# A change to a kernel

A Trainium2 kernel in raw Bass. Each change is traced through the code before it is run; then its result is given, and at the end why.

## The inputs

From the reference program:

~~~python
D_MODEL = 1024
BATCH = 1
SEQ = 512
DEPTH = 2
SSM_HEADS = 32
SSM_HEAD_DIM = 64
D_INNER = SSM_HEADS * SSM_HEAD_DIM
SSM_GROUPS = 4
D_STATE = 128
CONV_WIDTH = 4
CHUNK = 128
CONV_DIM = D_INNER + 2 * SSM_GROUPS * D_STATE
ATT_HEADS = 8
ATT_KV_HEADS = 2
ATT_HEAD_DIM = 128
ATT_WIDTH = ATT_HEADS * ATT_HEAD_DIM
IDX_HEADS = 8
IDX_DIM = 64
TOPK_MAX = 256
Q_BLOCK = 128
PEER_HEADS = 8
N_KEYS = 128
N_EXPERTS = N_KEYS * N_KEYS
PEER_TOPK = 16
PEER_QDIM = 256
PEER_BLOCK = 64
PLE_DIM = 256
ROPE_THETA = 10000.0
EPS = 1e-6
SPLITS = [D_INNER, CONV_DIM, SSM_HEADS, ATT_WIDTH, ATT_KV_HEADS * ATT_HEAD_DIM,
          ATT_KV_HEADS * ATT_HEAD_DIM, IDX_HEADS * IDX_DIM, IDX_DIM, IDX_HEADS, 2 * D_MODEL]
kernel_name = "hybrid_ssd_dsa_peer_block"
~~~

The reference program's inputs, by name, type and shape:

~~~text
x: float32 [1, 512, 1024]
p: float32 [2, 1, 512, 256]
positions: int32 [1, 512]
norm_mix: float32 [2, 1024]
w_in: float32 [2, 1024, 9320]
conv_w: float32 [2, 3072, 4]
conv_b: float32 [2, 3072]
dt_bias: float32 [2, 32]
a_log: float32 [2, 32]
d_skip: float32 [2, 32]
ssm_norm: float32 [2, 2048]
q_norm: float32 [2, 128]
k_norm: float32 [2, 128]
w_branch: float32 [2, 3072, 1024]
w_out: float32 [2, 1024, 1024]
norm_ffn: float32 [2, 1024]
peer_wq: float32 [2, 1024, 2048]
peer_keys: float32 [2, 8, 2, 128, 128]
peer_u: float32 [2, 16384, 1024]
peer_v: float32 [2, 16384, 1024]
norm_ple: float32 [2, 1024]
w_ple_gate: float32 [2, 1024, 1024]
w_ple_proj: float32 [2, 256, 1024]
~~~

## The kernel

This version passes the check below. Parts that the changes do not touch are left out, as marked.

~~~python
from contextlib import ExitStack, contextmanager
import numpy as np
import concourse.bass as bass
from concourse import mybir
F32, F32R, BF16 = mybir.dt.float32, mybir.dt.float32r, mybir.dt.bfloat16
I32, U32 = mybir.dt.int32, mybir.dt.uint32
ACT = mybir.ActivationFunctionType
ALU = mybir.AluOpType
AX = mybir.AxisListType
P = 128
D_MODEL, SEQ, DEPTH = 1024, 512, 2
KT = D_MODEL // P
NT = SEQ // P
SSM_HEADS, HEAD_P, GROUPS = 32, 64, 4
D_INNER = SSM_HEADS * HEAD_P
D_STATE, CONV_W = 128, 4
R_HEADS = SSM_HEADS // GROUPS
GW = D_INNER // GROUPS
CONV_TILES = GW // P + 2
ATT_HEADS, KV_HEADS, ATT_D = 8, 2, 128
REP = ATT_HEADS // KV_HEADS
IDX_HEADS, IDX_D, TOPK = 8, 64, 128
PEER_HEADS, N_KEYS, PEER_K, PEER_QD = 8, 128, 16, 256
PLE = 256
EPS = 1e-6
BIG, GONE = -1e30, -3e38
UNIT = 1024
U_IDX, U_ATT, U_SSM, U_GATES, U_OUT, U_WQ = 5, 10, CONV_TILES + 8, 2 * KT, KT, 2 * PEER_HEADS
GATE_AT = (4, 4, 4, 4)
GATE_BUFS = 4
NB = 4
BLOCKS = N_KEYS // NB
EARLY = N_KEYS // 2
U_PLE = 2 + KT
U_USED = U_IDX + KV_HEADS * U_ATT + GROUPS * U_SSM + U_GATES + U_OUT + U_WQ + 2 * N_KEYS + U_PLE
RAW_SLOTS, SLOTS = 2, 8
U_PAD = -U_USED % SLOTS
U_LAYER = U_USED + U_PAD
# ... lines 39 to 44 left out
N_PAR, N_NORMS = _at, 3 * KT
CST, _at = {}, 0
ROPE = ATT_D // 2 + IDX_D // 2
# ... lines 48 to 50 left out
N_CST = _at
MAGIC = 12582912.0
TWO_PI = [6.28125, 0.0019350051879882812, 3.0199159819e-07]
GRP = 32
N_GRP = SEQ // GRP
TB = 4
STEPS = 32
FILLS = STEPS * TB // GRP
ROWS = 4
U_LOOP = 8
class Tally:
    def __init__(self):
        self.n, self.terms = 0, None
    def next(self, k=1):
        self.n += k
        return self.now()
    def now(self):
        return self.n if self.terms is None else self.terms + self.n
class Channel:
    every = []
    def __init__(self, sem, name, depth=1):
        self.ready, self.free, self.depth = sem(name + "_ready"), sem(name + "_free"), depth
        self.tallies = {}
        Channel.every.append(self)
    def _tally(self, who):
        if who not in self.tallies:
            self.tallies[who] = Tally()
        return self.tallies[who]
    def to_write(self, who="writer"):
        return self._tally(who).next()
    def to_read(self, who):
        return self._tally(who).next()
    def all_read(self, who="writer"):
        t = self._tally(who)
        return t.n + self.depth if t.terms is None else t.terms + (t.n + self.depth)
    def slot(self, who="writer"):
        return (self._tally(who).n - 1) % self.depth
@contextmanager
def repeat(engine, count, per):
    with engine.Fori(0, count) as i:
        kept = [(t, d, t.n, t.terms) for t, d in per]
        for t, d, _, terms in kept:
            t.terms = i * d if terms is None else terms + i * d
        yield i
        for t, d, n, terms in kept:
            assert t.n - n == d, (t.n - n, d)
            t.n, t.terms = n + count * d, terms
def build(nc, w, params, cst, pos, x, p_emb, keys, gates_dram, early_dram, mix_dram, out, depth):
    ctx = ExitStack()
    with ctx:
        names = set()
        def sb(name, shape, dt=F32, stack=ctx):
            assert name not in names, name
            names.add(name)
            return stack.enter_context(nc.sbuf_tensor(name, shape, dt))
        def sem(name):
            return ctx.enter_context(nc.semaphore(name))
# ... lines 108 to 119 left out
        phase = ExitStack()
# ... lines 121 to 129 left out
        OFF = [P * j * (j + 1) // 2 for j in range(NT)]
        bias = sb("bias", [P, P * NT * (NT + 1) // 2], BF16, stack=mix)
        phase = ExitStack()
# ... lines 133 to 144 left out
        phase = ExitStack()
        over = ExitStack()
# ... lines 147 to 155 left out
        over = ExitStack()
# ... lines 157 to 160 left out
        phase = ExitStack()
        over = ExitStack()
# ... lines 163 to 168 left out
        over = ExitStack()
# ... lines 170 to 173 left out
        over = ExitStack()
        xs_t = sb("xs_t", [P, 2, SEQ], stack=over)
        over.close()
        dd = sb("dd", [P, 2, SEQ], stack=phase)
        prev = sb("prev", [P, GW], stack=phase)
        sss = sb("sss", [P, NT], stack=phase)
        phase.close()
        mix.close()
        peer = ExitStack()
        sel_t = sb("sel_t", [P, 3, SEQ], stack=peer)
        early = sb("early", [P, 2, SEQ], stack=peer)
        phase = ExitStack()
        pq_t = sb("pq_t", [P, 2 * PEER_HEADS, SEQ], stack=phase)
        key_sb = sb("key_sb", [P, 2 * PEER_HEADS, N_KEYS], stack=phase)
        ps = sb("ps", [P, 2 * PEER_HEADS, N_KEYS], stack=phase)
        cand = sb("cand", [P, PEER_HEADS, PEER_K * PEER_K], stack=phase)
# ... lines 190 to 199 left out
        phase = ExitStack()
        gbuf = sb("gbuf", [P, 2, N_KEYS, GRP], stack=phase)
        rows = sb("rows", [P, ROWS, 2, TB, N_KEYS], stack=phase)
        phase.close()
        phase = ExitStack()
        g_in = sb("g_in", [P, 2, N_GRP, NB, GRP], stack=phase)
        gel = sb("gel", [P, 2, SEQ], stack=phase)
        back = sb("back", [P, 2, NB, SEQ], stack=phase)
        e_hi, e_lo = (sb(n, [P, 2, NB, SEQ], F32R, stack=phase) for n in ("e_hi", "e_lo"))
        phase.close()
        peer.close()
        phase = ExitStack()
        pad = sb("ple_pad", [P, 5 * SEQ + 3 * NT * ROPE + 2 * NT], stack=phase)
        pf = sb("pf", [P, 2, SEQ], stack=phase)
        p_hi, p_lo = sb("p_hi", [P, 2, SEQ], F32R, stack=phase), sb("p_lo", [P, 2, SEQ], F32R, stack=phase)
        pp = sb("pp", [P, KT, SEQ], stack=phase)
        pg = sb("pg", [P, 2, SEQ], stack=phase)
        phase.close()
        bk = [ctx.enter_context(nc.psum_tensor(f"bank{b}", [P, 512], F32)) for b in range(8)]
        Channel.every = []
        bank_free = [sem(f"bank{b}_free") for b in range(8)]
        to_act, to_dve = ([sem(f"bank{b}_{n}") for b in range(8)] for n in ("to_act", "to_dve"))
# ... lines 222 to 227 left out
        x_new = sem("x_new")
# ... lines 229 to 236 left out
        scores = Channel(sem, "scores", 4)
        probs, probs_n = sem("probs"), sem("probs_n")
        p_turn = Channel(sem, "p_turn", 2)
        a_chan = Channel(sem, "a_chan")
# ... lines 241 to 246 left out
        xdec = Channel(sem, "xdec")
        state = Channel(sem, "state")
        y_sq, y_sqd, y_root, y_norm = sem("y_sq"), sem("y_sqd"), sem("y_root"), sem("y_norm")
        s_chan, s_high = Channel(sem, "s_chan"), sem("s_high")
# ... lines 251 to 261 left out
        back_landed = [sem("back_landed0"), sem("back_landed1")]
        gelus, e_prod, e_high = Channel(sem, "gelus", 2), sem("e_prod"), sem("e_high")
        e_chan = Channel(sem, "e_chan", 2 * NB)
        p_in, p_high, p_split, pp_done = sem("p_in"), sem("p_high"), sem("p_split"), sem("pp_done")
        pg_chan = Channel(sem, "pg_chan", 2)
        out_done = sem("out_done")
        Z_BANKS = (7, 6, 7, 4)
        GATE_BANKS = (0, 4, 1, 5)
        block = ctx.enter_context(nc.Block())
        @block.sync
        def _(sp):
            sp.dma_start(cs[:], cst).then_inc(cst_in, 16)
            sp.dma_start(pos_i[:], pos).then_inc(pos_in, 16)
# ... lines 275 to 279 left out
            with sp.Fori(0, depth * U_LAYER // RAW_SLOTS - 1) as i:
                for s in range(RAW_SLOTS):
                    sp.wait_ge(units.ready, i * RAW_SLOTS + (s + 1))
                    sp.dma_start(w_raw[:, s], w[i * RAW_SLOTS + (s + RAW_SLOTS)]).then_inc(raw_in[s], 16)
            sp.wait_ge(x_new, 3 * KT * depth)
            sp.dma_start(out, x_res[:]).then_inc(out_done, 16)
            sp.wait_ge(out_done, 16)
# ... lines 287 to 296 left out
            def split(n):
                units.to_write()
                s = units.slot()
                pool.wait_ge(raw_in[n % RAW_SLOTS], raw_tally[n % RAW_SLOTS].next(16))
                pool.wait_ge(units.free, units._tally("writer").now())
                pool.tensor_tensor(w_hi[:, s], w_raw[:, n % RAW_SLOTS], zeros, ALU.add)
                pool.drain()
                pool.tensor_tensor(w_lo[:, s], w_raw[:, n % RAW_SLOTS], w_hi[:, s].bitcast(F32),
                                   ALU.subtract).then_inc(units.ready, 1)
# ... lines 306 to 324 left out
        def _(pe):
# ... lines 326 to 332 left out
            W, A = (w_hi, w_lo), (h_hi, h_lo)
            THREE = ((0, 0), (0, 1), (1, 0))
            used, due = [0], [0]
            def take(n=1):
                due[0], used[0] = due[0] + used[0], n
                slots = []
                for _ in range(n):
                    pe.wait_ge(units.ready, units.to_read("pe"))
                    slots.append(units.slot("pe"))
                return slots[0] if n == 1 else slots
            def hand_back(mm):
                if due[0]:
                    mm.then_inc(units.free, due[0])
                due[0] = 0
            def settle():
                pe.drain().then_inc(units.free, due[0] + used[0])
                due[0] = used[0] = 0
            def fill(b):
                pe.wait_ge(bank_free[b], n_fill[b].next())
                return bk[b]
            h_seen = [KT]
            def h_ready(k):
                if k >= h_seen[0]:
                    pe.wait_ge(hid.ready, hid.to_read("pe"))
                    h_seen[0] = k + 1
            def rows_of(o, s, at, n, k, j, first, last):
                h_ready(k)
                for q, (a, b) in enumerate(THREE):
                    mm = pe.matmul(o, A[b][:, k, j * P:(j + 1) * P], W[a][:, s, at:at + n],
                                   start=first and q == 0, stop=last and q == 2)
                    if q == 0:
                        hand_back(mm)
                return mm
            def cols_of(o, s, at, act, first, last):
                for q, (a, b) in enumerate(THREE):
                    mm = pe.matmul(o, W[a][:, s, at:at + P], act[b], start=first and q == 0, stop=last and q == 2)
                    if q == 0:
                        hand_back(mm)
                return mm
            def token_rows(b0, n_units, per, n, reader):
                for u in range(n_units):
                    s = take()
                    for j in range(NT):
                        o = fill(b0 + j) if u == 0 else bk[b0 + j]
                        for kk in range(per):
                            k = per * u + kk
                            mm = rows_of(o[:, 0:n], s, kk * n, n, k, j, k == 0, k == KT - 1)
                        if u == n_units - 1:
                            mm.then_inc(reader[b0 + j], 1)
            def channel_tile(b, reader):
                s = take()
                o = fill(b)
                for k in range(KT):
                    h_ready(k)
                    mm = cols_of(o[:], s, k * P, (A[0][:, k], A[1][:, k]), k == 0, k == KT - 1)
                mm.then_inc(reader[b], 1)
            def branch(chan, a_parts):
                pe.wait_ge(chan.ready, chan.to_read("pe"))
                for u in range(4):
                    s = take()
                    for mmi in range(2):
                        b = 6 + mmi
                        o = fill(b)
                        for k in range(4):
                            mm = cols_of(o[:], s, (mmi * 4 + k) * P, (a_parts[0][:, k], a_parts[1][:, k]), k == 0, k == 3)
                        mm.then_inc(to_dve[b], 1)
                pe.drain().then_inc(chan.free, 1)
            def norm():
                o = fill(0)
                for m in range(KT):
                    pe.wait_ge(squares.ready, squares.to_read("pe"))
                    mm = pe.matmul(o[:], ones, sq[:, m % 2], start=m == 0, stop=m == KT - 1)
                    mm.then_inc(squares.free, 1)
                pe.drain().then_inc(to_act[0], 1)
            def turn(b, tiles, reader):
                o = fill(b)
                for i, t in enumerate(tiles):
                    mm = pe.transpose(o[:, i * P:(i + 1) * P], t, ident)
                mm.then_inc(reader[b], 1)
# ... lines 412 to 415 left out
            for L in range(depth):
# ... lines 417 to 445 left out
                for g in range(KV_HEADS):
# ... lines 447 to 455 left out
                    for s in range(len(steps) + 3):
# ... lines 457 to 461 left out
                        if 0 <= s - 2 < len(steps):
                            h, j = steps[s - 2]
                            pe.wait_ge(probs_n, t_pn.next())
                            b = 2 + s % 2
                            o = fill(b)
                            for i in range(j + 1):
                                mm = pe.transpose(o[:, i * P:(i + 1) * P], sc[:, (s - 2) % 4, i * P:(i + 1) * P], ident)
                            mm.then_inc(to_act[b], 1)
                            pe.drain().then_inc(scores.free, 1)
                        if 0 <= s - 3 < len(steps):
                            h, j = steps[s - 3]
                            pe.wait_ge(p_turn.ready, p_turn.to_read("pe"))
                            o = fill(4 + h % 2) if j == 0 else bk[4 + h % 2]
                            for i in range(j + 1):
                                mm = pe.matmul(o[:, j * P:(j + 1) * P], v_sb[:, i], p_t[:, (s - 3) % 2, i * P:(i + 1) * P],
                                               start=i == 0, stop=i == j)
                            mm.then_inc(p_turn.free, 1)
                            if j == NT - 1:
                                pe.drain().then_inc(to_act[4 + h % 2], 1)
                    branch(a_chan, (a_hi, a_lo))
                def z_quarters(first, n):
                    for i in range(first, first + n):
                        j, u = i // 4, i % 4
                        b = Z_BANKS[j]
                        o = fill(b) if u == 0 else bk[b]
                        for k in (2 * u, 2 * u + 1):
                            mm = rows_of(o[:], z_slots[u], k % 2 * 512, 512, k, j, k == 0, k == KT - 1)
                    if u == 3:
                        mm.then_inc(to_act[b], 1)
                for g in range(GROUPS):
                    for n in range(CONV_TILES + 2):
# ... lines 493 to 533 left out
                            (pe.drain() if q == R_HEADS - 1 else mm).then_inc(mt.free, 1)
                    pe.wait_ge(btok_done, t_btok.next())
                    for c in range(NT - 1):
                        pe.wait_ge(xdec.ready, xdec.to_read("pe"))
                        o = fill(6)
                        pe.matmul(o[:], b_tok[:, c], acc[:, 0], start=True, stop=True).then_inc(to_dve[6], 1)
                        pe.drain().then_inc(xdec.free, 1)
                        if c < 2:
                            z_quarters(12 + 2 * c, 2)
                        pe.wait_ge(state.ready, state.to_read("pe"))
                        o = fill(7)
                        pe.matmul(o[:], c_t[:, (c + 1) * P:(c + 2) * P], prev[:], start=True, stop=True)\
                          .then_inc(to_dve[7], 1)
                        pe.drain().then_inc(state.free, 1)
                    if g < GROUPS - 1:
                        channel_tile(0, to_act)
                    else:
                        pe.drain().then_inc(hid.free, 1)
                    pe.wait_ge(y_norm, t_ynorm.next())
                    for i in range(4):
# ... lines 554 to 565 left out
                def key_scores(j):
                    for q in range(4):
                        o = fill(q)
                        for i in range(4):
                            n = 4 * q + i
                            mm = pe.matmul(o[:, i * P:(i + 1) * P], pq_t[:, n, j * P:(j + 1) * P], key_sb[:, n],
                                           start=True, stop=True)
                        mm.then_inc(to_act[q], 1)
# ... lines 574 to 608 left out
                for early_ones in (True, False):
                  with repeat(pe, BLOCKS // 4, [(units._tally("pe"), (2 if early_ones else 4) * NB),
# ... lines 611 to 613 left out
                    for b2 in range(2):
# ... lines 615 to 618 left out
                        for half in range(2):
                            for part in (range(NB - 1), range(NB - 1, NB)):
                                for mi in range(4):
                                    o = fill(4 + mi) if part[0] == 0 else bk[4 + mi]
                                    for e in part:
                                        if half == 0 and mi == 0:
                                            pe.wait_ge(e_chan.ready, e_chan.to_read("pe"))
                                        mm = cols_of(o[:], slots[e], (4 * half + mi) * P,
                                                     (e_hi[:, b2, e], e_lo[:, b2, e]), e == 0, e == NB - 1)
                                    if part[0] == NB - 1:
                                        mm.then_inc(to_dve[4 + mi], 1)
                        pe.drain().then_inc(e_chan.free, NB)
                    settle()
                pe.drain().then_inc(hid.free, 1)
                norm()
                pe.wait_ge(p_split, L + 1)
                for u in range(2):
                    s = take()
                    for i in range(4):
                        o = fill(i)
                        for k in range(2):
                            mm = cols_of(o[:], s, (i * 2 + k) * P, (p_hi[:, k], p_lo[:, k]), k == 0, k == 1)
                        mm.then_inc(to_act[i], 1)
                h_seen[0] = 0
                for m in range(KT):
                    channel_tile(m % 4, to_act)
                pe.drain().then_inc(hid.free, 1)
                if U_PAD:
                    take(U_PAD)
                settle()
        @block.scalar
        def _(act):
            def full(b):
                act.wait_ge(to_act[b], n_act[b].next())
                return bk[b]
            t = {n: Tally() for n in ("x", "hf", "dt", "adt", "ss", "apair", "sc", "pt", "taps", "dd", "ysq", "yss",
                                      "gate", "prod", "g_out0", "g_out1", "early0", "early1",
                                      "gate_out0", "gate_out1")}
            def norm():
                if t["x"].n == 0 and L == 0 and not t["hf"].n:
                    act.wait_ge(x_in, 16)
                    fresh = False
                else:
                    fresh = True
                for m in range(KT):
                    if fresh:
                        act.wait_ge(x_new, t["x"].next())
                    act.wait_ge(squares.free, squares.to_write())
                    act.activation(sq[:, m % 2], x_res[:, m], ACT.Square).then_inc(squares.ready, 1)
                o = full(0)
                act.activation(rs[:], o[:], ACT.Sqrt, bias=EPS, scale=1.0 / D_MODEL).then_inc(rs_root, 1)
                act.drain().then_inc(bank_free[0], 1)
                act.wait_ge(hid.free, hid.to_write("act"))
                for m in range(KT):
                    act.wait_ge(hf_done, t["hf"].next())
                    act.activation(h_hi[:, m], hf[:, m % 2], ACT.Copy).then_inc(hh_done, 1)
# ... lines 675 to 678 left out
            for L in range(depth):
                def par(name, a=0, b=None, L=L):
                    lo, hi = PAR[name]
                    lo, hi = lo + a, hi if b is None else lo + b
                    return pn[:, L, lo:hi] if hi <= N_NORMS else pr[:, lo - N_NORMS:hi - N_NORMS]
                n_gate = [0]
                def put_gate(b, buf):
                    n, s = n_gate[0], n_gate[0] % 2
                    o = full(b)
                    act.wait_ge(gate_out[s], t[f"gate_out{s}"].next(16))
                    act.activation(buf[:, s], o[:], ACT.Sigmoid).then_inc(bank_free[b], 1)
                    act.drain()
                    act.dma_start(mix_dram[L, n], buf[:, s]).then_inc(gate_out[s], 16)
                    n_gate[0] += 1
                def gates_gone():
                    for s in range(2):
                        act.wait_ge(gate_out[s], t[f"gate_out{s}"].now() + 16)
# ... lines 696 to 728 left out
                for g in range(KV_HEADS):
# ... lines 730 to 746 left out
                    for s in range(len(steps) + 3):
                        if s < len(steps):
                            h, j = steps[s]
                            q, wd = s % 4, (j + 1) * P
                            act.wait_ge(scores.ready, scores.to_read("act"))
                            act.activation(sc[:, q, 0:wd], sc[:, q, 0:wd], ACT.Exp, bias=mx[:, q, 1:2],
                                           scale=ATT_D ** -0.5, accum_out=sm[:, q, 0:1]).then_inc(probs, 1)
                        if 0 <= s - 2 < len(steps):
                            h, j = steps[s - 2]
                            b = 2 + s % 2
                            o = full(b)
                            act.wait_ge(p_turn.free, p_turn.to_write())
                            act.activation(p_t[:, (s - 2) % 2, 0:(j + 1) * P], o[:, 0:(j + 1) * P], ACT.Copy)\
                               .then_inc(p_turn.ready, 1)
                            act.drain().then_inc(bank_free[b], 1)
                        if 0 <= s - 3 < len(steps) and steps[s - 3][1] == NT - 1:
                            h = steps[s - 3][0]
                            if h == 0:
                                act.wait_ge(a_chan.free, a_chan.to_write("act"))
                            o = full(4 + h % 2)
                            act.activation(a_hi[:, h], o[:], ACT.Copy).then_inc(a_high, 1)
                for g in range(GROUPS):
                    for n in range(CONV_TILES + 1):
                        if n < CONV_TILES:
                            i = g * CONV_TILES + n
                            o = full(n % 4)
                            if n == 0:
                                act.wait_ge(s_chan.free, s_chan.to_write("act"))
                            act.drain()
                            act.activation(acc[:, n % 2], o[:], ACT.Identity, bias=par("conv_b", i, i + 1),
                                           scale=par("conv_w", i * CONV_W + 3, i * CONV_W + 4)).then_inc(tap0, 1)
                        if n >= 1:
                            m = n - 1
                            act.wait_ge(taps, t["taps"].next())
                            act.wait_ge(conv_out.free, conv_out.to_write())
                            dst = b_t[:] if m == 0 else c_t[:] if m == 1 else xs_t[:, m % 2]
                            act.activation(dst, acc[:, m % 2], ACT.Silu).then_inc(conv_out.ready, 1)
# ... lines 784 to 788 left out
                    def silu_z(j):
                        o = full(Z_BANKS[j])
                        act.activation(sz[:, j], o[:], ACT.Silu).then_inc(sz_done, 1)
                        act.drain().then_inc(bank_free[Z_BANKS[j]], 1)
# ... lines 793 to 829 left out
                def put_early(tile, n):
                    o = full(4 + n % 2)
                    act.wait_ge(early_out[n % 2], t[f"early{n % 2}"].next(16))
                    act.activation(early[:, n % 2], o[:], ACT.Gelu).then_inc(bank_free[4 + n % 2], 1)
                    act.drain()
                    act.dma_start(early_dram[L, tile], early[:, n % 2]).then_inc(early_out[n % 2], 16)
                def key_scores():
                    act.wait_ge(ps_done.free, ps_done.to_write())
                    for q in range(4):
                        o = full(q)
                        mm = act.activation(ps[:, 4 * q:4 * q + 4].rearrange("p a b -> p (a b)"), o[:], ACT.Copy)
                        if q == 3:
                            mm.then_inc(ps_done.ready, 1)
                        act.drain().then_inc(bank_free[q], 1)
# ... lines 844 to 879 left out
                def load(b2, block, with_early):
                    act.wait_ge(g_load.free, g_load.to_write())
                    act.dma_start(g_in[:, b2], gd[block]).then_inc(g_landed[b2], 16)
                    if with_early:
                        act.dma_start(back[:, b2], ed[block]).then_inc(back_landed[b2], 16)
                def high(b2, e, value):
                    act.wait_ge(e_prod, t["prod"].next())
                    act.wait_ge(e_chan.free, e_chan.to_write("act"))
                    act.activation(e_hi[:, b2, e], value, ACT.Copy).then_inc(e_high, 1)
                def pair(i, first, was_early, ahead, early_ahead):
                    for b2 in range(2):
                        for e in range(NB + 1):
                            if was_early:
                                if e < NB:
                                    high(b2, e, back[:, b2, e])
                                continue
                            if e < NB:
                                o = full(e)
                                act.wait_ge(gelus.free, gelus.to_write())
                                act.activation(gel[:, e % 2], o[:], ACT.Gelu).then_inc(gelus.ready, 1)
                                act.drain().then_inc(bank_free[e], 1)
                            if e >= 1:
                                high(b2, e - 1, gel[:, (e - 1) % 2])
                        if ahead:
                            load(b2, i * 2 + (first + b2 + 2), early_ahead)
                for b2 in range(2):
                    load(b2, b2, True)
                half = BLOCKS // 4
                grow = [(g_load._tally("writer"), 2), (e_chan._tally("act"), 2 * NB), (t["prod"], 2 * NB)]
                more = [(n_act[b], 2) for b in range(NB)] + [(gelus._tally("writer"), 2 * NB)]
                with repeat(act, half - 1, grow) as i:
                    pair(i, 0, True, True, True)
                pair(half - 1, 0, True, True, False)
                with repeat(act, half - 1, grow + more) as i:
                    pair(i, BLOCKS // 2, False, True, False)
                pair(half - 1, BLOCKS // 2, False, False, False)
                act.wait_ge(x_new, t["x"].now() + 1)
                act.dma_start(pf[:], p_emb[L]).then_inc(p_in, 16)
                act.wait_ge(p_in, 16 * (L + 1))
                act.activation(p_hi[:].rearrange("p a n -> p (a n)"), pf[:].rearrange("p a n -> p (a n)"), ACT.Copy)\
                   .then_inc(p_high, 1)
                norm()
                for m in range(KT):
                    o = full(m % 4)
                    act.activation(pp[:, m], o[:], ACT.Copy).then_inc(pp_done, 1)
                    act.drain().then_inc(bank_free[m % 4], 1)
                for m in range(KT):
                    o = full(m % 4)
                    act.wait_ge(pg_chan.free, pg_chan.to_write())
                    act.activation(pg[:, m % 2], o[:], ACT.Sigmoid).then_inc(pg_chan.ready, 1)
                    act.drain().then_inc(bank_free[m % 4], 1)
        @block.vector
        def _(dve):
            def full(b):
                dve.wait_ge(to_dve[b], n_dve[b].next())
                return bk[b]
            def bc(ap, axis, shape):
                return ap.unsqueeze(axis).broadcast_to(shape)
# ... lines 938 to 940 left out
            def low(hi_sem, key, hi, lo, full_value):
                dve.wait_ge(hi_sem, t[key].next())
                return dve.tensor_tensor(lo, full_value, hi.bitcast(F32), ALU.subtract)
            def norm(g):
                dve.wait_ge(rs_root, t["rs"].next())
                dve.reciprocal(rs[:], rs[:])
                dve.drain()
                for m in range(KT + 1):
                    if m < KT:
                        dve.scalar_tensor_tensor(hf[:, m % 2], x_res[:, m], g[:, m:m + 1], rs[:], ALU.mult, ALU.mult)\
                           .then_inc(hf_done, 1)
                        dve.drain()
                    if m >= 1:
                        q = m - 1
                        low(hh_done, "hh", h_hi[:, q], h_lo[:, q], hf[:, q % 2]).then_inc(hid.ready, 1)
                        dve.drain()
            def rope(x1, x2, c, s, tm, o1, o2):
                dve.drain()
                dve.tensor_tensor(tm[0], x1, c, ALU.mult)
                dve.tensor_tensor(tm[1], x2, s, ALU.mult)
                dve.tensor_tensor(tm[2], x1, s, ALU.mult)
                dve.tensor_tensor(tm[3], x2, c, ALU.mult)
                dve.drain()
                dve.tensor_tensor(o1, tm[0], tm[1], ALU.subtract)
                return dve.tensor_tensor(o2, tm[2], tm[3], ALU.add)
# ... lines 966 to 979 left out
            EDGE = 3.1415925
# ... lines 981 to 992 left out
            for L in range(depth):
                def par(name, a=0, b=None, L=L):
                    lo, hi = PAR[name]
                    lo, hi = lo + a, hi if b is None else lo + b
                    return pn[:, L, lo:hi] if hi <= N_NORMS else pr[:, lo - N_NORMS:hi - N_NORMS]
# ... lines 998 to 1051 left out
                for j in range(1, NT):
                    wd = (j + 1) * P
                    I = score[:, 0:wd]
# ... lines 1055 to 1073 left out
                for g in range(KV_HEADS):
# ... lines 1075 to 1103 left out
                    for s in range(len(steps) + 3):
                        if s < len(steps):
# ... lines 1106 to 1113 left out
                            dve.tensor_scalar(mx[:, q, 1:2], mx[:, q, 0:1], -(ATT_D ** -0.5), None, ALU.mult)\
                               .then_inc(scores.ready, 1)
                        if 0 <= s - 1 < len(steps):
                            h, j = steps[s - 1]
# ... lines 1118 to 1123 left out
                        if 0 <= s - 3 < len(steps) and steps[s - 3][1] == NT - 1:
# ... lines 1125 to 1127 left out
                            if h == REP - 1:
                                dve.drain().then_inc(a_chan.ready, 1)
                    for m in range(KT):
                        o = full(6 + m % 2)
                        if g == 0:
                            mm = dve.tensor_copy(y_att[:, m], o[:])
                        else:
                            mm = dve.tensor_tensor(y_att[:, m], y_att[:, m], o[:], ALU.add)
                        mm.then_inc(bank_free[6 + m % 2], 1)
                dve.wait_ge(decay_done, L + 1)
                for g in range(GROUPS):
                    for n in range(CONV_TILES + 3):
                        if n < CONV_TILES:
                            i = (g * CONV_TILES + n) * CONV_W
                            o = bk[n % 4]
                            dve.wait_ge(tap0, t["tap0"].next())
# ... lines 1144 to 1167 left out
                    for r in range(R_HEADS + 1):
                        if r < R_HEADS:
                            hh = g * R_HEADS + r
                            o = full(4 + r % 2)
                            dve.wait_ge(mt.free, mt.to_write())
                            d3 = dd[:, r % 2].rearrange("p (c l) -> p c l", c=NT)
                            dve.tensor_tensor(d3, o[:].rearrange("p (c l) -> p c l", c=NT),
# ... lines 1175 to 1181 left out
                            dve.tensor_tensor(dd[:, q], dd[:, q], cb[:].rearrange("p c l -> p (c l)"), ALU.mult)\
                               .then_inc(mt.ready, 1)
                    hs = slice(g * R_HEADS, (g + 1) * R_HEADS)
                    sh = [P, R_HEADS, HEAD_P]
                    for c in range(NT):
                        if c < NT - 1:
                            dve.wait_ge(xdec.free, xdec.to_write())
                            dve.tensor_tensor(acc[:, 0].rearrange("p (h d) -> p h d", h=R_HEADS),
                                              xdt[:, c].rearrange("p (h d) -> p h d", h=R_HEADS),
                                              bc(dtb["decay"][:, c, hs], 2, sh), ALU.mult).then_inc(xdec.ready, 1)
                        o = full(c)
                        dve.tensor_tensor(yy[:, c], yy[:, c], o[:], ALU.add).then_inc(bank_free[c], 1)
                        if c > 0:
# ... lines 1195 to 1199 left out
                            dve.tensor_tensor(yy[:, c], yy[:, c], dd[:, 0], ALU.add)
                        dve.drain()
                        dve.wait_ge(sz_done, t["sz"].next())
                        dve.tensor_tensor(yy[:, c], yy[:, c], sz[:, c], ALU.mult).then_inc(y_sq, 1)
                        if c < NT - 1:
                            o = full(6)
                            dve.wait_ge(state.free, state.to_write())
                            if c == 0:
                                mm = dve.tensor_copy(prev[:], o[:])
                            else:
                                pv3 = prev[:].rearrange("p (h d) -> p h d", h=R_HEADS)
                                dve.tensor_tensor(pv3, pv3, bc(dtb["c_dec"][:, c, hs], 2, sh), ALU.mult)
                                dve.drain()
                                mm = dve.tensor_tensor(prev[:], prev[:], o[:], ALU.add)
                            mm.then_inc(state.ready, 1)
                            dve.drain().then_inc(bank_free[6], 1)
                    dve.wait_ge(y_root, t["yroot"].next())
# ... lines 1217 to 1221 left out
                    for i in range(4):
# ... lines 1223 to 1225 left out
                        dve.scalar_tensor_tensor(s_lo[:, i], o[:], par("ssm_norm", k, k + 1), s_hi[:, i].bitcast(F32),
                                                 ALU.mult, ALU.subtract).then_inc(bank_free[4 + i % 2], 1)
                    dve.drain().then_inc(s_chan.ready, 1)
                    for m in range(KT + 1):
                        if m < KT:
                            o = full(6 + m % 2)
                            if g == 0:
                                mm = dve.tensor_copy(y_ssm[:, m], o[:])
                            else:
                                mm = dve.tensor_tensor(y_ssm[:, m], y_ssm[:, m], o[:], ALU.add)
                            mm.then_inc(bank_free[6 + m % 2], 1)
                        if g < GROUPS - 1:
                            continue
                        if m < KT:
                            b = m % GATE_BUFS
                            dve.wait_ge(gate_landed[b], t_landed[b].next(16))
                            dve.tensor_tensor(y_att[:, m], y_att[:, m], gate_t[:, b, 0], ALU.mult)
                            dve.drain()
# ... lines 1244 to 1249 left out
                for m in range(KT):
                    o = full(m % 4)
                    dve.tensor_tensor(x_res[:, m], x_res[:, m], o[:], ALU.add).then_inc(bank_free[m % 4], 1)
                    dve.drain().then_inc(x_new, 1)
                norm(par("norm_ffn"))
                for j in range(NT):
# ... lines 1256 to 1327 left out
                def gated(b2, was_early):
                    dve.wait_ge(g_landed[b2], t[f"land{b2}"].next(16))
                    if was_early:
                        dve.wait_ge(back_landed[b2], t[f"back{b2}"].next(16))
                    for e in range(NB + 1):
                        if e < NB:
                            v = back[:, b2, e] if was_early else gel[:, e % 2]
                            if not was_early:
                                dve.wait_ge(gelus.ready, gelus.to_read("dve"))
                            v = v.rearrange("p (g t) -> p g t", g=N_GRP)
                            dve.tensor_tensor(v, v, g_in[:, b2, :, e], ALU.mult).then_inc(e_prod, 1)
                            dve.drain()
                        if e >= 1:
                            v = back[:, b2, e - 1] if was_early else gel[:, (e - 1) % 2]
                            low(e_high, "ehigh", e_hi[:, b2, e - 1], e_lo[:, b2, e - 1], v).then_inc(e_chan.ready, 1)
                            if not was_early:
                                dve.drain().then_inc(gelus.free, 1)
                        if e == (NB if was_early else NB - 1):
                            dve.drain().then_inc(g_load.free, 1)
                def add_down(last=False):
                    for m in range(KT):
                        o = full(4 + m % 4)
                        dve.tensor_tensor(x_res[:, m], x_res[:, m], o[:], ALU.add).then_inc(bank_free[4 + m % 4], 1)
                        if last:
                            dve.drain().then_inc(x_new, 1)
                    dve.drain()
                half = BLOCKS // 4
                grow = [(n_dve[b], 4) for b in range(4, 8)] + [(t["ehigh"], 2 * NB), (t["land0"], 16), (t["land1"], 16)]
                gated(0, True)
                with repeat(dve, half - 1, grow + [(t["back0"], 16), (t["back1"], 16)]):
                    for b2 in range(2):
                        gated(1 - b2, True)
                        add_down()
                gated(1, True)
                add_down()
                add_down()
                with repeat(dve, half - 1, grow + [(gelus._tally("dve"), 2 * NB)]):
                    for b2 in range(2):
                        gated(b2, False)
                        add_down()
                for b2 in range(2):
                    gated(b2, False)
                    add_down(last=b2 == 1)
                dve.wait_ge(p_high, L + 1)
                dve.tensor_tensor(p_lo[:].rearrange("p a n -> p (a n)"), pf[:].rearrange("p a n -> p (a n)"),
                                  p_hi[:].rearrange("p a n -> p (a n)").bitcast(F32), ALU.subtract).then_inc(p_split, 1)
                norm(par("norm_ple"))
                dve.wait_ge(pp_done, KT * (L + 1))
                for m in range(KT):
                    dve.wait_ge(pg_chan.ready, pg_chan.to_read("dve"))
                    dve.tensor_tensor(pg[:, m % 2], pg[:, m % 2], pp[:, m], ALU.mult)
                    dve.drain()
                    dve.tensor_tensor(x_res[:, m], x_res[:, m], pg[:, m % 2], ALU.add).then_inc(pg_chan.free, 1)
                    dve.drain().then_inc(x_new, 1)
def _rows(a, per):
    k, n = a.shape
    return a.reshape(k // (P * per), per, P, n).transpose(0, 2, 1, 3).reshape(-1, P, per * n)
def _cols(a):
    k, n = a.shape
    return a.reshape(k // P, P, n // P, P).transpose(2, 1, 0, 3).reshape(-1, P, k)
# ... lines 1388 to 1395 left out
    fill = np.zeros((D_MODEL, P - IDX_D - IDX_HEADS - SSM_HEADS), np.float32)
    out = [_rows(part["qi"], 2), _rows(np.concatenate([part["ki"], part["wi"], part["dt"], fill], 1), KT)]
    def branch(rows):
        return (rows.reshape(4, P, 4, 2, P).transpose(2, 1, 3, 0, 4).reshape(4, P, UNIT))
# ... lines 1400 to 1426 left out
def _params(L, a):
    order = []
    for g in range(GROUPS):
        order += [D_INNER // P + g, D_INNER // P + GROUPS + g] + [g * GW // P + i for i in range(GW // P)]
    rows = lambda v: np.broadcast_to(v[None], (P, v.shape[0]))
    cw = a["conv_w"][L].reshape(-1, P, CONV_W)[order].transpose(1, 0, 2).reshape(P, -1)
    cb = a["conv_b"][L].reshape(-1, P)[order].T
    return np.concatenate([a["norm_mix"][L].reshape(KT, P).T, a["norm_ffn"][L].reshape(KT, P).T,
                           a["norm_ple"][L].reshape(KT, P).T, cw, cb, a["ssm_norm"][L].reshape(-1, P).T,
                           rows(a["dt_bias"][L]), rows(a["a_log"][L]), rows(a["d_skip"][L]),
                           rows(a["q_norm"][L]), rows(a["k_norm"][L])], 1)
def _constants():
    i = np.arange(P)
    f = np.float32
    inv = [f(1) / (f(10000.0) ** (np.arange(0, d, 2, dtype=f) / f(d))) for d in (ATT_D, IDX_D)]
    row = lambda v: np.broadcast_to(np.asarray(v, f)[None], (P, len(v)))
    return np.concatenate([np.eye(P, dtype=f), np.ones((P, P), f), (i[None] >= i[:, None]).astype(f),
                           np.where(i[None] > i[:, None], f(BIG), f(0)), row(i), row(inv[0]), row(inv[1])], 1)
def kernel(**inputs):
# ... lines 1446 to 1459 left out
    aps = {n: nc.dram_tensor("in_" + n, v.shape, mybir.dt.from_np(v.dtype), kind="ExternalInput").ap()
           for n, v in arrays.items()}
    gates = nc.dram_tensor("gates", (DEPTH, N_GRP, P, N_KEYS, GRP), F32, kind="Internal").ap()
    early = nc.dram_tensor("early_gelu", (DEPTH, EARLY, P, SEQ), F32, kind="Internal").ap()
    mix_gates = nc.dram_tensor("mix_gates", (DEPTH, 2 * KT, P, SEQ), F32, kind="Internal").ap()
    out = nc.dram_tensor("out_x", (P, KT, SEQ), F32, kind="ExternalOutput").ap()
# ... lines 1466 to 1470 left out
~~~

## The check

Each version is built for the chip and then run in the instruction-level simulator with its race detector on. The run must end, and the outputs must be finite and agree with the reference within bounds. A version can fail by a data race, a semaphore race, a deadlock, NaN or inf, wrong values, a read of memory that it has not written, or a refusal by the build. The simulator fills memory that was never written with NaN and refuses most reads of bytes that still belong to an earlier tile. The race detector takes semaphore waits and drains, with what follows from them, as order. Queue order serves between TensorE's matmuls and transposes, except in the row-tile case below; on another engine it does not order a compute instruction's write after an earlier compute instruction's read, whatever the distance. It also counts as data races, when nothing orders them, two engines on one PSUM bank and 32-partition quadrant, reads included; two matmuls from different row tiles of one tiling mode into one bank and quadrant; and two Pool instructions in which different Q7 cores both read or both write the same 16 partitions, the cores being counted from each operand's start partition. A wait on an engine's compute instruction covers its earlier compute instructions. Most reads of SBUF or PSUM bytes last written under another tensor's name are refused, padding included.

## Change 1, to the kernel above

~~~diff
--- before.py
+++ after.py
@@ -180,6 +180,9 @@
         phase.close()
         mix.close()
         peer = ExitStack()
+        over = ExitStack()
+        p_hi, p_lo = sb("p_hi", [P, 2, SEQ], F32R, stack=over), sb("p_lo", [P, 2, SEQ], F32R, stack=over)
+        over.close()
         sel_t = sb("sel_t", [P, 3, SEQ], stack=peer)
         early = sb("early", [P, 2, SEQ], stack=peer)
         phase = ExitStack()
@@ -204,14 +207,15 @@
         phase = ExitStack()
         g_in = sb("g_in", [P, 2, N_GRP, NB, GRP], stack=phase)
         gel = sb("gel", [P, 2, SEQ], stack=phase)
-        back = sb("back", [P, 2, NB, SEQ], stack=phase)
         e_hi, e_lo = (sb(n, [P, 2, NB, SEQ], F32R, stack=phase) for n in ("e_hi", "e_lo"))
+        over = ExitStack()
+        back = sb("back", [P, 2, NB, SEQ], stack=over)
+        over.close()
+        pf = sb("pf", [P, 2, SEQ], stack=phase)
         phase.close()
         peer.close()
         phase = ExitStack()
         pad = sb("ple_pad", [P, 5 * SEQ + 3 * NT * ROPE + 2 * NT], stack=phase)
-        pf = sb("pf", [P, 2, SEQ], stack=phase)
-        p_hi, p_lo = sb("p_hi", [P, 2, SEQ], F32R, stack=phase), sb("p_lo", [P, 2, SEQ], F32R, stack=phase)
         pp = sb("pp", [P, KT, SEQ], stack=phase)
         pg = sb("pg", [P, 2, SEQ], stack=phase)
         phase.close()
@@ -265,6 +269,8 @@
         p_in, p_high, p_split, pp_done = sem("p_in"), sem("p_high"), sem("p_split"), sem("pp_done")
         pg_chan = Channel(sem, "pg_chan", 2)
         out_done = sem("out_done")
+        def ple_bank(m):
+            return 1 + m % 3
         Z_BANKS = (7, 6, 7, 4)
         GATE_BANKS = (0, 4, 1, 5)
         block = ctx.enter_context(nc.Block())
@@ -396,7 +402,6 @@
                         for k in range(4):
                             mm = cols_of(o[:], s, (mmi * 4 + k) * P, (a_parts[0][:, k], a_parts[1][:, k]), k == 0, k == 3)
                         mm.then_inc(to_dve[b], 1)
-                pe.drain().then_inc(chan.free, 1)
             def norm():
                 o = fill(0)
                 for m in range(KT):
@@ -467,7 +472,6 @@
                             for i in range(j + 1):
                                 mm = pe.transpose(o[:, i * P:(i + 1) * P], sc[:, (s - 2) % 4, i * P:(i + 1) * P], ident)
                             mm.then_inc(to_act[b], 1)
-                            pe.drain().then_inc(scores.free, 1)
                         if 0 <= s - 3 < len(steps):
                             h, j = steps[s - 3]
                             pe.wait_ge(p_turn.ready, p_turn.to_read("pe"))
@@ -537,14 +541,12 @@
                         pe.wait_ge(xdec.ready, xdec.to_read("pe"))
                         o = fill(6)
                         pe.matmul(o[:], b_tok[:, c], acc[:, 0], start=True, stop=True).then_inc(to_dve[6], 1)
-                        pe.drain().then_inc(xdec.free, 1)
                         if c < 2:
                             z_quarters(12 + 2 * c, 2)
                         pe.wait_ge(state.ready, state.to_read("pe"))
                         o = fill(7)
                         pe.matmul(o[:], c_t[:, (c + 1) * P:(c + 2) * P], prev[:], start=True, stop=True)\
                           .then_inc(to_dve[7], 1)
-                        pe.drain().then_inc(state.free, 1)
                     if g < GROUPS - 1:
                         channel_tile(0, to_act)
                     else:
@@ -627,18 +629,19 @@
                                                      (e_hi[:, b2, e], e_lo[:, b2, e]), e == 0, e == NB - 1)
                                     if part[0] == NB - 1:
                                         mm.then_inc(to_dve[4 + mi], 1)
-                        pe.drain().then_inc(e_chan.free, NB)
                     settle()
                 pe.drain().then_inc(hid.free, 1)
-                norm()
                 pe.wait_ge(p_split, L + 1)
                 for u in range(2):
                     s = take()
                     for i in range(4):
-                        o = fill(i)
+                        b = ple_bank(4 * u + i)
+                        o = fill(b)
                         for k in range(2):
                             mm = cols_of(o[:], s, (i * 2 + k) * P, (p_hi[:, k], p_lo[:, k]), k == 0, k == 1)
-                        mm.then_inc(to_act[i], 1)
+                        mm.then_inc(to_act[b], 1)
+                    if u == 0:
+                        norm()
                 h_seen[0] = 0
                 for m in range(KT):
                     channel_tile(m % 4, to_act)
@@ -759,6 +762,7 @@
                             act.activation(p_t[:, (s - 2) % 2, 0:(j + 1) * P], o[:, 0:(j + 1) * P], ACT.Copy)\
                                .then_inc(p_turn.ready, 1)
                             act.drain().then_inc(bank_free[b], 1)
+                            act.drain().then_inc(scores.free, 1)
                         if 0 <= s - 3 < len(steps) and steps[s - 3][1] == NT - 1:
                             h = steps[s - 3][0]
                             if h == 0:
@@ -910,19 +914,19 @@
                 with repeat(act, half - 1, grow) as i:
                     pair(i, 0, True, True, True)
                 pair(half - 1, 0, True, True, False)
+                act.dma_start(pf[:], p_emb[L]).then_inc(p_in, 16)
                 with repeat(act, half - 1, grow + more) as i:
                     pair(i, BLOCKS // 2, False, True, False)
-                pair(half - 1, BLOCKS // 2, False, False, False)
-                act.wait_ge(x_new, t["x"].now() + 1)
-                act.dma_start(pf[:], p_emb[L]).then_inc(p_in, 16)
                 act.wait_ge(p_in, 16 * (L + 1))
                 act.activation(p_hi[:].rearrange("p a n -> p (a n)"), pf[:].rearrange("p a n -> p (a n)"), ACT.Copy)\
                    .then_inc(p_high, 1)
-                norm()
+                pair(half - 1, BLOCKS // 2, False, False, False)
                 for m in range(KT):
-                    o = full(m % 4)
+                    if m == 4:
+                        norm()
+                    o = full(ple_bank(m))
                     act.activation(pp[:, m], o[:], ACT.Copy).then_inc(pp_done, 1)
-                    act.drain().then_inc(bank_free[m % 4], 1)
+                    act.drain().then_inc(bank_free[ple_bank(m)], 1)
                 for m in range(KT):
                     o = full(m % 4)
                     act.wait_ge(pg_chan.free, pg_chan.to_write())
@@ -1134,6 +1138,7 @@
                         else:
                             mm = dve.tensor_tensor(y_att[:, m], y_att[:, m], o[:], ALU.add)
                         mm.then_inc(bank_free[6 + m % 2], 1)
+                    dve.drain().then_inc(a_chan.free, 1)
                 dve.wait_ge(decay_done, L + 1)
                 for g in range(GROUPS):
                     for n in range(CONV_TILES + 3):
@@ -1185,7 +1190,6 @@
                     sh = [P, R_HEADS, HEAD_P]
                     for c in range(NT):
                         if c < NT - 1:
-                            dve.wait_ge(xdec.free, xdec.to_write())
                             dve.tensor_tensor(acc[:, 0].rearrange("p (h d) -> p h d", h=R_HEADS),
                                               xdt[:, c].rearrange("p (h d) -> p h d", h=R_HEADS),
                                               bc(dtb["decay"][:, c, hs], 2, sh), ALU.mult).then_inc(xdec.ready, 1)
@@ -1203,7 +1207,6 @@
                         dve.tensor_tensor(yy[:, c], yy[:, c], sz[:, c], ALU.mult).then_inc(y_sq, 1)
                         if c < NT - 1:
                             o = full(6)
-                            dve.wait_ge(state.free, state.to_write())
                             if c == 0:
                                 mm = dve.tensor_copy(prev[:], o[:])
                             else:
@@ -1234,6 +1237,8 @@
                             else:
                                 mm = dve.tensor_tensor(y_ssm[:, m], y_ssm[:, m], o[:], ALU.add)
                             mm.then_inc(bank_free[6 + m % 2], 1)
+                            if m == KT - 1:
+                                dve.drain().then_inc(s_chan.free, 1)
                         if g < GROUPS - 1:
                             continue
                         if m < KT:
@@ -1350,7 +1355,7 @@
                         dve.tensor_tensor(x_res[:, m], x_res[:, m], o[:], ALU.add).then_inc(bank_free[4 + m % 4], 1)
                         if last:
                             dve.drain().then_inc(x_new, 1)
-                    dve.drain()
+                    dve.drain().then_inc(e_chan.free, NB)
                 half = BLOCKS // 4
                 grow = [(n_dve[b], 4) for b in range(4, 8)] + [(t["ehigh"], 2 * NB), (t["land0"], 16), (t["land1"], 16)]
                 gated(0, True)
@@ -1365,12 +1370,12 @@
                     for b2 in range(2):
                         gated(b2, False)
                         add_down()
+                dve.wait_ge(p_high, L + 1)
+                dve.tensor_tensor(p_lo[:].rearrange("p a n -> p (a n)"), pf[:].rearrange("p a n -> p (a n)"),
+                                  p_hi[:].rearrange("p a n -> p (a n)").bitcast(F32), ALU.subtract).then_inc(p_split, 1)
                 for b2 in range(2):
                     gated(b2, False)
                     add_down(last=b2 == 1)
-                dve.wait_ge(p_high, L + 1)
-                dve.tensor_tensor(p_lo[:].rearrange("p a n -> p (a n)"), pf[:].rearrange("p a n -> p (a n)"),
-                                  p_hi[:].rearrange("p a n -> p (a n)").bitcast(F32), ALU.subtract).then_inc(p_split, 1)
                 norm(par("norm_ple"))
                 dve.wait_ge(pp_done, KT * (L + 1))
                 for m in range(KT):
~~~

### Trace

**Step 1. Hunks in order.**
- `p_hi`, `p_lo` move to the start of `peer`, under `sel_t` and `early`.
- `back` moves into `over`, which closes; `pf` takes its first bytes. `pp` and `pg` now follow `ple_pad` directly.
- New `ple_bank(m) = 1 + m % 3`.
- PE: the drains that raised `chan.free`, `scores.free`, `xdec.free`, `state.free` and `e_chan.free` go. The PLE products use `ple_bank`, with `norm()` after u = 0.
- ACT: raises `scores.free` after the `p_t` copy. The `pf` DMA goes before the second loop and the `p_hi` copy before the last pair; `norm()` sits before m = 4.
- DVE: raises `a_chan.free`, `s_chan.free` and `e_chan.free`; drops the waits on `xdec.free` and `state.free`; makes `p_lo` before the last two `gated` calls.

**Step 2. Addresses, relative to the start of `peer`.** `sel_t` is 3\*512\*4 = 6144 bytes: 0..6144. `early` is 6144..10240. `p_hi` is 0..4096 and `p_lo` 4096..8192. `g_in` is 10240..26624, `gel` ..30720, `e_hi` ..47104, `e_lo` ..63488, `back` 63488..79872, `pf` 63488..67584. The pad is (2560 + 1152 + 8)\*4 = 14880 bytes, so if this phase has the same start, `pp` is 14880..31264 and `pg` 31264..35360. The peak does not grow. Each name is still allocated once.

**Step 3. Can the `pf` DMA hit `back[:, 0, 0:2]` while it is read?** The early blocks are 0..15. The last early `pair` issues loads 17 and 18 before the DMA. With two initial credits, load 18 waits `g_load.free` for sixteen finished `gated` calls. An early `gated` raises it at e == NB by a drain, after `low` on entry 3. That `low` waited `e_high`, so ACT's reads are done as well, and `back_landed` was waited earlier. Nothing loads `back` again in this layer, because `early_ahead` is False. The writes and reads of `back` therefore all precede `pf`.

**Step 4. Are `sel_t` and `early` dead when `p_hi`/`p_lo` are written?** The ACT copy stands after seven trips of non-early blocks. The gates in DRAM come from the selection, and `load` reads them; any block covers all N_GRP groups, so every group must have been written by then. Entries in `early_dram` must have landed before `back` loads them. The final ordering waits are among left-out lines (844 to 879, 1256 to 1327), but the required read after write carries both facts to ACT, and through `g_landed`/`back_landed` to DVE. No printed line uses either tensor later in the layer. `p_in` reaches 16\*(L+1), since each layer has one DMA.

**Step 5. Does the norm scratch (`sq`, `hf`, `rs`) share bytes with `p_hi`?** PE reads `p_hi` for u = 1 after `norm()`, so this would matter. Their allocations are left out. The pad's 5\*SEQ equals their total size, but it equals `sel_t` plus `early` too. This stays unproved either way.

**Step 6. `p_high` and `p_split`.** ACT's copy needs only `p_in` and the end of loop two. Inside that loop ACT's `high` needs `e_chan.free`, which DVE raises in its own loop. DVE then waits `p_high`, with no last-pair work required of it. It writes `p_lo` and raises `p_split`; PE waits L+1 afterwards. No circle.

**Step 7. `e_chan.free`, by hand.** Initial credit is 8. Blocks 0 and 1 use 8. DVE order: gated 0, gated 1, add_down 0 (free = 12), gated 2 (writes 9..12, met), add_down 1 (16), gated 3 (met). A middle trip repeats this. At the end of the early half come gated 15, add_down 14, add_down 15, and gated 16 needs block 14 freed, which it is. Calls: 14+2 and 14+2 = 32 blocks. Each `add_down` waits twice per bank 4..7, and the last `to_dve[7]` comes from half 1, mi 3, e 3. PE matmuls complete in order, so all reads of `e_hi` and `e_lo` are over. DVE overwrites `e_lo` only after that.

**Step 8. PLE banks.** u = 0 uses 1,2,3,1 and u = 1 uses 2,3,1,2. ACT reads 1,2,3,1, then bank 0 in the norm, then 2,3,1,2. The second fill of bank 1 waits for `pp[0]`'s drain, which ACT reaches without the norm. PE's norm needs squares, ACT's squares need `x_new`, and DVE's last `add_down` needs only PE's earlier products. `hid.free` is raised before all of this. The order is consistent, with no two engines on a bank.

**Step 9. `pp` over `g_in`, `gel`, `e_hi`.** `pp[0]` waits `to_act[1]`, after PE waited the last `e_chan.ready`. DVE's final `low` raised that after every product, so reads of `g_in` and `gel` are done. `pp[7]` ends 544 bytes into `e_hi`; `pg` lies there too. The PE reads of those bytes precede the PLE matmuls that ACT waited on. Closed by `full(ple_bank(m))`.

**Step 10. `scores.free`.** ACT's `full(b)` proves the transposes read `sc`, and the drain then raises one per step. DVE at step s needs step s-4's credit, from ACT trip s-2, whose transpose needs `probs_n` of s-4 from DVE trip s-3. It is earlier, so no cycle; at s = 4 that is ACT trip 2 and DVE trip 1.

**Step 11. `a_chan.free` and `s_chan.free`.** DVE's eighth `full` waits the last branch matmul, u = 3 mmi = 1, so PE's reads of the hi and lo parts are finished. One credit per group is kept. For g = 1 ACT waits a credit DVE gave before its own g = 1 loop. For group g+1, ACT at n = 0 waits `s_chan.free`, raised at m = 7 in DVE, which needs PE's branch only. At g = 3, m = 7 also follows gate waits for m ≤ 6; PE's banks already depended on those for m ≤ 5.

**Step 12. `xdec` and `state`.** DVE writes `acc[:, 0]` at c = 1 after `full(6)` at c = 0, which is the matmul that read it; same for c = 2. At c = 0 the removed wait met initial or old credit only, and c = 2's read had `full(6)` too. For `prev`, PE's read raises `to_dve[7]`, matched by bank 7's reader in 1195 to 1199 (left out), ahead of the `prev` write at the next c. `c_t` and `acc` in the next group come after ACT's `s_chan.free` wait.

**Step 13. Weighing.** Counts balance, no cycle appears, and the reused bytes have ordering chains. The riskiest new access is `p_hi`/`p_lo` over `sel_t` and `early`, held by the loads from DRAM that precede it; the unseen home of the norm scratch is the remaining doubt, and would give a data race or foreign bytes. The forecast is a pass.

Verdict before the run: it passes the check (chance of passing: 75 in 100).

### Result

The version read memory that it had not written, or went out of bounds.

~~~text
RuntimeError: Attempt to read data for sbuf tensor p_hi (id: 71) accessed memory that's potentially conflicting with
  - sq (line 105, 
~~~

## Trying a fix

Step 5 left this overlap open; the message settles it. A read of `p_hi` meets bytes that `sq` shares. Line 105 is the shared return in `sb`, so it does not place `sq`, and the text is cut there. The PE reads `p_hi` for u = 0, then runs `norm()`, whose input is the ACT's Square into `sq[:, m % 2]`, then reads `p_hi` again for u = 1. The change set this off by putting `p_hi` and `p_lo` at the start of `peer`; `p_lo` likely meets `hf` or `rs` in the same way. The repair needs bytes clear of the norm scratch and idle from the `p_hi` copy to u = 1. The rest of dead `back`, behind `pf`, serves: its early use is over, and `norm()` keeps its new place.

~~~diff
--- before.py
+++ after.py
@@ -181,7 +181,4 @@
         mix.close()
         peer = ExitStack()
-        over = ExitStack()
-        p_hi, p_lo = sb("p_hi", [P, 2, SEQ], F32R, stack=over), sb("p_lo", [P, 2, SEQ], F32R, stack=over)
-        over.close()
         sel_t = sb("sel_t", [P, 3, SEQ], stack=peer)
         early = sb("early", [P, 2, SEQ], stack=peer)
@@ -213,4 +210,5 @@
         over.close()
         pf = sb("pf", [P, 2, SEQ], stack=phase)
+        p_hi, p_lo = sb("p_hi", [P, 2, SEQ], F32R, stack=phase), sb("p_lo", [P, 2, SEQ], F32R, stack=phase)
         phase.close()
         peer.close()
~~~

Relative to `peer`, `pf` takes 63488..67584, `p_hi` ..71680 and `p_lo` ..75776, inside the old `back` (..79872), so the peak stays. `pg` ends at 35360, and the scratch likely lies inside the pad of 14880 bytes. The ACT's wait for load 17 follows `gated` on block 15, so `back` is finished before these writes. The remaining risk is a fault in the moved credits that this read hid; their counts recount correctly. Chance of passing: 85 in 100.

The patched version passed the check.

The pass bears out the new place for both tensors; the patched version was not run on a chip. The patch cures the fault, adds no wait and gives up only the place at the start of `peer`; the moved `norm()` stays. That `p_lo` met `hf` or `rs` is a guess at left-out lines, which no run tested alone. "load 17" in the forecast counts from 0 and is step 3's load 18; the two initial credits of `g_load` behind that count stand on left-out lines.

## Why change 1 failed

The rule, that most reads of bytes last written under another name are refused, is the check's. By its place and the message, `ple_pad` kept these reads clear of `sq` before the change: the ACT wrote `p_hi` ahead of its `norm()` then too, so the old place had to be clear of the scratch. A chip would be harmed as well: by the code's order the second half would, in the shared bytes, multiply squares in place of the embedding.

The trace in hindsight. Step 5 asked the right question and left it unproved; step 13 then forecast a pass over that open doubt, and wrongly ranked `sel_t` and `early` as the riskiest earlier owners. Its "the reused bytes have ordering chains" does not make `p_hi` safe from `sq`: the ACT's squares come between the `p_hi` copy and the PE's u = 1 reads. Step 4 tested only those two. The printed hint was `pad = sb("ple_pad", [P, 5 * SEQ + 3 * NT * ROPE + 2 * NT], stack=phase)`: 14880 bytes kept at the start of the phase that held `p_hi` before the change, which suggests that something still live sits there while the norm and the PLE products run.

Step 5 took the equal total of `sel_t` plus `early` as a neutral reading. Yet by their printed uses `sq` (two SEQ rows), `hf` (two) and `rs` (one) are in use in that phase, and no printed line uses `sel_t` or `early` there. The liveness overlap did not need the moved `norm()`: in the old order the PE's reads of `p_hi` all came after the norm. The move only puts the u = 0 reads ahead of the PE's `norm()` and leaves the u = 1 reads behind it.

Step 12 also closed `prev` on left-out lines; the patched version keeps that change and passed the check. Step 11 is off by one at g = 3: the PE's fill for m = 7 needs the `bank_free[7]` that the DVE raises at m = 5, before its gate wait for m = 5, so the PE's banks in that branch depended on the gate waits for m ≤ 4 only. This makes no cycle.

To carry over. When a tensor moves into bytes that a pad kept clear, find what the pad protects, and check the writes of each tensor against every read of the other, whether or not the change also moves a helper such as `norm()`.
